# A change to a kernel

A Trainium2 kernel in Tile for eight cores. Each change is traced through the code before it is run; then its result is given, and at the end why.

## The reference

~~~python
import math
import jax, jax.numpy as jnp
from jax import lax
import numpy as np
D_MODEL = 2048
BATCH = 1
SEQ = 256
DEPTH = 1
MEM_LEN = 256
D_ATTN = D_MODEL // 2
D_POOL = D_MODEL - D_ATTN
DIFF_HEAD_DIM = 128
N_DIFF_HEADS = D_ATTN // (2 * DIFF_HEAD_DIM)
D_IN = 3 * D_ATTN + D_POOL
POOL_WINDOWS = (2, 4, 8, 16)
N_POOL_GROUPS = len(POOL_WINDOWS)
POOL_GROUP_DIM = D_POOL // N_POOL_GROUPS
N_XATTN_HEADS = 4
XATTN_HEAD_DIM = D_MODEL // N_XATTN_HEADS
D_FF = -(-8 * D_MODEL // (3 * 256)) * 256
Q_BLOCK = 128
EPS = 1e-6
NEG_INF = -1e30
kernel_name = "hymba_diffattn_pool_hybrid"
def _lambda_init(layer_idx):
    return 0.8 - 0.6 * math.exp(-0.3 * layer_idx)
def _rmsnorm(x, g):
    x32 = x.astype(jnp.float32)
    y = x32 * lax.rsqrt(jnp.mean(x32 * x32, axis=-1, keepdims=True) + EPS)
    return (y * g.astype(jnp.float32)).astype(x.dtype)
def _diff_attention(q, k, v, lam):
    B, S, H, _, d = q.shape
    nb = S // Q_BLOCK
    qh = q.transpose(0, 2, 3, 1, 4)
    kh = k.transpose(0, 2, 3, 1, 4)
    vh = v.transpose(0, 2, 1, 3)
    qb = qh.reshape(B, H, 2, nb, Q_BLOCK, d).transpose(3, 0, 1, 2, 4, 5)
    kpos = jnp.arange(S)
    scale = d ** -0.5
    def block(args):
        i, qi = args
        qpos = i * Q_BLOCK + jnp.arange(Q_BLOCK)
        s = jnp.einsum('bhmqd,bhmkd->bhmqk', qi, kh).astype(jnp.float32) * scale
        s = jnp.where(kpos[None, :] <= qpos[:, None], s, NEG_INF)
        p = jax.nn.softmax(s, axis=-1)
        wgt = p[:, :, 0] - lam * p[:, :, 1]
        return jnp.einsum('bhqk,bhkd->bhqd', wgt.astype(vh.dtype), vh)
    o = lax.map(block, (jnp.arange(nb), qb))
    return o.transpose(1, 0, 3, 2, 4).reshape(B, S, H, 2 * d)
def _multiscale_pool(u, w, scale):
    B, S, C = u.shape
    u32 = u.astype(jnp.float32)
    cs = jnp.concatenate([jnp.zeros((B, 1, C), jnp.float32), jnp.cumsum(u32, axis=1)], axis=1)
    csg = cs.reshape(B, S + 1, N_POOL_GROUPS, POOL_GROUP_DIM)
    ug = u32.reshape(B, S, N_POOL_GROUPS, POOL_GROUP_DIM)
    t = jnp.arange(S)
    outs = []
    for g, wl in enumerate(POOL_WINDOWS):
        upper = csg[:, 1:, g]
        lower = jnp.concatenate([jnp.zeros((B, wl - 1, POOL_GROUP_DIM), jnp.float32),
                                 csg[:, :S - wl + 1, g]], axis=1)
        cnt = jnp.minimum(t + 1, wl).astype(jnp.float32)[None, :, None]
        outs.append((upper - lower) / cnt - ug[:, :, g])
    pooled = jnp.stack(outs, axis=2).astype(u.dtype)
    mixed = jnp.einsum('bsgc,gcd->bsgd', pooled, w)
    return mixed.reshape(B, S, C) * scale
def _cross_attention(h, m, wq, wkv, wo):
    B, S, _ = h.shape
    M = m.shape[1]
    q = (h @ wq).reshape(B, S, N_XATTN_HEADS, XATTN_HEAD_DIM)
    kv = (m @ wkv).reshape(B, M, 2, N_XATTN_HEADS, XATTN_HEAD_DIM)
    k, v = kv[:, :, 0], kv[:, :, 1]
    s = jnp.einsum('bshd,bmhd->bhsm', q, k).astype(jnp.float32) * (XATTN_HEAD_DIM ** -0.5)
    p = jax.nn.softmax(s, axis=-1).astype(v.dtype)
    o = jnp.einsum('bhsm,bmhd->bshd', p, v).reshape(B, S, D_MODEL)
    return o @ wo
def _swiglu(h, w_gate, w_up, w_down):
    return (jax.nn.silu(h @ w_gate) * (h @ w_up)) @ w_down
def setup_float32(seed: int = 0) -> dict:
    key = jax.random.key(0)
    ks = jax.random.split(key, 24)
    def nrm(k, shape, s):
        return jax.random.normal(k, shape, jnp.float32) * s
    def gain(k, shape):
        return 1.0 + 0.02 * jax.random.normal(k, shape, jnp.float32)
    return {
        "x": nrm(ks[0], (BATCH, SEQ, D_MODEL), 1.0),
        "mem": nrm(ks[1], (BATCH, MEM_LEN, D_MODEL), 1.0),
        "norm_mix": gain(ks[2], (DEPTH, D_MODEL)),
        "w_in": nrm(ks[3], (DEPTH, D_MODEL, D_IN), D_MODEL ** -0.5),
        "lambda_q1": nrm(ks[4], (DEPTH, DIFF_HEAD_DIM), 0.1),
        "lambda_k1": nrm(ks[5], (DEPTH, DIFF_HEAD_DIM), 0.1),
        "lambda_q2": nrm(ks[6], (DEPTH, DIFF_HEAD_DIM), 0.1),
        "lambda_k2": nrm(ks[7], (DEPTH, DIFF_HEAD_DIM), 0.1),
        "subln": gain(ks[8], (DEPTH, 2 * DIFF_HEAD_DIM)),
        "pool_w": nrm(ks[9], (DEPTH, N_POOL_GROUPS, POOL_GROUP_DIM, POOL_GROUP_DIM), POOL_GROUP_DIM ** -0.5),
        "pool_scale": gain(ks[10], (DEPTH, D_POOL)),
        "w_o": nrm(ks[11], (DEPTH, D_MODEL, D_MODEL), D_MODEL ** -0.5),
        "norm_xattn": gain(ks[12], (DEPTH, D_MODEL)),
        "norm_mem": gain(ks[13], (DEPTH, D_MODEL)),
        "wq_x": nrm(ks[14], (DEPTH, D_MODEL, D_MODEL), D_MODEL ** -0.5),
        "wkv_x": nrm(ks[15], (DEPTH, D_MODEL, 2 * D_MODEL), D_MODEL ** -0.5),
        "wo_x": nrm(ks[16], (DEPTH, D_MODEL, D_MODEL), D_MODEL ** -0.5),
        "norm_ffn": gain(ks[17], (DEPTH, D_MODEL)),
        "w_gate": nrm(ks[18], (DEPTH, D_MODEL, D_FF), D_MODEL ** -0.5),
        "w_up": nrm(ks[19], (DEPTH, D_MODEL, D_FF), D_MODEL ** -0.5),
        "w_down": nrm(ks[20], (DEPTH, D_FF, D_MODEL), D_FF ** -0.5),
        "norm_final": gain(ks[21], (D_MODEL,)),
    }
def reference_float32(x, mem, norm_mix, w_in, lambda_q1, lambda_k1, lambda_q2, lambda_k2,
              subln, pool_w, pool_scale, w_o, norm_xattn, norm_mem, wq_x, wkv_x,
              wo_x, norm_ffn, w_gate, w_up, w_down, norm_final):
    B, S, _ = x.shape
    for l in range(DEPTH):
        lam_init = _lambda_init(l)
        h = _rmsnorm(x, norm_mix[l])
        proj = h @ w_in[l]
        q = proj[..., :D_ATTN].reshape(B, S, N_DIFF_HEADS, 2, DIFF_HEAD_DIM)
        k = proj[..., D_ATTN:2 * D_ATTN].reshape(B, S, N_DIFF_HEADS, 2, DIFF_HEAD_DIM)
        v = proj[..., 2 * D_ATTN:3 * D_ATTN].reshape(B, S, N_DIFF_HEADS, 2 * DIFF_HEAD_DIM)
        u = proj[..., 3 * D_ATTN:]
        lam = (jnp.exp(jnp.sum(lambda_q1[l].astype(jnp.float32) * lambda_k1[l].astype(jnp.float32)))
               - jnp.exp(jnp.sum(lambda_q2[l].astype(jnp.float32) * lambda_k2[l].astype(jnp.float32)))
               + lam_init)
        o_attn = _diff_attention(q, k, v, lam)
        o_attn = (_rmsnorm(o_attn, subln[l]) * (1.0 - lam_init)).reshape(B, S, D_ATTN)
        o_pool = _multiscale_pool(u, pool_w[l], pool_scale[l])
        x = x + jnp.concatenate([o_attn, o_pool], axis=-1) @ w_o[l]
        hx = _rmsnorm(x, norm_xattn[l])
        m = _rmsnorm(mem, norm_mem[l])
        x = x + _cross_attention(hx, m, wq_x[l], wkv_x[l], wo_x[l])
        hf = _rmsnorm(x, norm_ffn[l])
        x = x + _swiglu(hf, w_gate[l], w_up[l], w_down[l])
    return _rmsnorm(x, norm_final)
_drawn_inputs = setup_float32
def setup_float32(seed=0):
    import zlib
    import numpy as np
    out = dict(_drawn_inputs(seed))
    spreads = {}
    factors = {'norm_mix': 2.795,
     'lambda_q1': 7.738,
     'subln': 6.254,
     'pool_scale': 5.693,
     'norm_xattn': 8.0,
     'norm_mem': 8.0,
     'norm_ffn': 4.758,
     'norm_final': 2.764}
    for name, (base, spread) in spreads.items():
        noise = np.random.default_rng([zlib.crc32(name.encode()), seed]).standard_normal(out[name].shape)
        drawn = base * np.exp(spread * noise) if base else spread * noise
        out[name] = __import__('jax').numpy.asarray(drawn.astype(out[name].dtype))
    for name, factor in factors.items():
        out[name] = (out[name] * factor).astype(out[name].dtype)
    return out
def setup_inputs():
    return {k: jnp.asarray(v).astype(jnp.bfloat16) for k, v in setup_float32(0).items()}
def reference(**inputs):
    out = reference_float32(**{k: v.astype(jnp.float32) for k, v in inputs.items()})
    return jax.tree.map(lambda v: v.astype(jnp.bfloat16), out)
~~~

## The kernel

This version passes the check below. Parts that the changes do not touch are left out, as marked.

~~~python
import math
import numpy as np
import ml_dtypes
from concourse import mybir
import concourse.bass as bass
from concourse.libnrt import get_dma_mask_from_physical, logical_to_physical_core_id
GROUP = [list(range(8))]
EPS = 1e-6
ALL = ("core_a", "core_b", "hbm")
AF = mybir.ActivationFunctionType
OP = mybir.AluOpType
AX = mybir.AxisListType
ET = mybir.EngineType
def input_shard_spec():
    return {
        "x": (None, None, ALL),
        "mem": (None, None, ALL),
        "norm_mix": (None, ALL),
        "norm_mem": (None, ALL),
        "norm_xattn": (None, ALL),
        "norm_ffn": (None, ALL),
        "norm_final": (ALL,),
# ... lines 23 to 29 left out
def _consts():
# ... lines 31 to 33 left out
    for r in range(8):
# ... lines 35 to 37 left out
        for i in range(2):
# ... lines 39 to 44 left out
            A = np.where((s <= t) & (s > t - wl), 1.0 / cnt, 0.0) - (s == t)
            outh[r, :, i * 128:(i + 1) * 128] = A
        out[r, :, 256] = 1.0 - j
        out[r, :, 257] = j
    return out.astype(ml_dtypes.bfloat16), outh.astype(np.float16)
def kernel(tc, ins, outs):
    nc = tc.nc
    bf = mybir.dt.bfloat16
# ... lines 53 to 55 left out
    KB = 1024
# ... lines 57 to 59 left out
    with tc.sbuf_pool(name="sb", bufs=1) as sb, tc.psum_pool(name="ps", bufs=4) as pp:
        cur = [108 * KB]
        def at(off, shape, dt, name):
            return sb.tile(shape, dt, name=name, tag=name, offset=off)
        def new(shape, dt, name):
            n = 4 if dt == f32 else 2
            for s in shape[1:]:
                n *= s
            n = (n + 31) // 32 * 32
            t = at(cur[0], shape, dt, name)
            cur[0] += n
            assert cur[0] <= 200 * KB, (name, cur[0])
            return t
        def bank(dt=f32, tag="bk"):
            return pp.tile([128, 512 if dt == f32 else 1024], dt, name="bank", tag=tag)
        def acc():
            return bank(f32, "acc")
        xs = at(0, [128, 2, 256], bf, "xs")
        ms = at(1 * KB, [128, 2, 256], bf, "ms")
        XTt = [at(8 * KB, [128, 8, 128], hf, "XT00"), at(10 * KB, [128, 8, 128], hf, "XT01"), at(12 * KB, [128, 8, 256], hf, "XT1")]
        XT = [[XTt[0][:], XTt[1][:]], [XTt[2][:, :, 0:128], XTt[2][:, :, 128:256]]]
        MT = [at((24 + 4 * z) * KB, [128, 8, 256], hf, f"MT{z}") for z in range(2)]
        wi = at(32 * KB, [128, 2, 2, 8, 256], bf, "wi")
        wk = at(48 * KB, [128, 2, 8, 256], bf, "wk")
        wv = at(56 * KB, [128, 2, 8, 256], bf, "wv")
        wo = at(76 * KB, [128, 16, 256], bf, "wo")
        wq = at(84 * KB, [128, 16, 256], bf, "wq")
        wox = at(92 * KB, [128, 16, 256], bf, "wox")
        Exs = new([128, 8, 4], bf, "Exs")
        Ems = new([128, 8, 4], bf, "Ems")
        E1p = new([128, 8, 256], hf, "E1p")
        E1a = new([128, 8, 256], hf, "E1a")
        E2a = new([128, 8, 256], hf, "E2a")
        E2b = new([128, 8, 256], hf, "E2b")
        E2s = new([128, 8, 4], bf, "E2s")
        E3 = [[new([128, 8, 128], bf, f"E3{c}{s}") for s in range(2)] for c in range(2)]
        E4a = new([128, 8, 256], bf, "E4a")
        E4b = new([128, 8, 256], bf, "E4b")
        E4s = new([128, 8, 4], bf, "E4s")
        E5 = [new([128, 8, 256], bf, f"E5{i}") for i in range(5)] + [new([128, 8, 256], bf, "E55")]
        E6 = [new([128, 8, w], bf, f"E6{c}") for c, w in enumerate((258, 130, 130))]
        ORA = new([128, 2, 512], hf, "ORA")
        ORB = new([128, 2, 512], hf, "ORB")
        Kr = new([128, 2, 256], hf, "Kr")
        PTr = new([128, 2, 128], hf, "PTr")
        qR = new([128, 2, 128], hf, "qR")
        cst = new([128, 258], bf, "cst")
        idt = new([128, 128], bf, "idt")
        csth = new([128, 256], hf, "csth")
        idh = new([128, 128], hf, "idh")
        mask = cst[:, 0:256]
        ident = idt[:]
        Apool = csth[:, 0:128], csth[:, 128:256]
        identh = idh[:]
        grow = new([12, 128], bf, "grow")
        gmx = new([128, 4], bf, "gmx")
        gT = new([128, 48], f32, "gT")
        gF = new([128, 256], bf, "gF")
        pw = new([128, 2, 256], bf, "pw")
        ones = new([128, 128], f32, "ones")
        onesb = new([128, 128], bf, "onesb")
        o2048 = new([128, 1], bf, "o2048")
        small = new([128, 96], f32, "small")
        sqa = new([128, 256], bf, "sqa")
        sqd = new([128, 256], bf, "sqd")
        diag = new([128, 2, 128], f32, "diag")
# ... lines 126 to 129 left out
        sc = [0]
        def col(n=1):
            c = small[:, sc[0]:sc[0] + n]
            sc[0] += n
            return c
        SYNC = mybir.DependencyInfo(mybir.DependencyClass.Sync, mybir.DependencyReason.DATA)
        V, A, G, PE = nc.vector, nc.scalar, nc.gpsimd, nc.tensor
        recv = [*XTt, *MT, Exs, Ems, E1p, E1a, E2a, E2b, E2s, *E3[0], *E3[1], E4a, E4b, E4s, *E5, *E6, Kr, qR, PTr]
        x, mem = ins["x"], ins["mem"]
        wz = new([128, 256], bf, "wz")
        V.memset(onesb[:], 1.0)
        V.memset(wz[:], 0.0)
        G.affine_select(idt[:], onesb[:], [[1, 128]], OP.is_equal, 0.0, base=0, channel_multiplier=-1)
        nc.sync.dma_start(out=xs[:], in_=x[0].rearrange("(t p) f -> p t f", p=128))
        nc.scalar.dma_start(out=gmx[:, 0:2], in_=ins["norm_mix"][0].rearrange("(c p) -> p c", p=128))
        nc.scalar.dma_start(out=ms[:], in_=mem[0].rearrange("(t p) f -> p t f", p=128))
# ... lines 146 to 149 left out
        with tc.collective(replica_groups=GROUP, shared_outs=[t[:] for t in recv] + [ORA[:, 1, :], ORB[:, 1, :]], sems=37) as cc, \
                tc.manual_schedule():
            S = list(cc.sems)
            si = [0]
            L = S[36]
            sent = [0]
            def chip(arm):
                me = arm.logical % 8
                ph = [logical_to_physical_core_id(arm.logical - me + r, arm.node_id_4) for r in range(8)]
                return me, ph, [get_dma_mask_from_physical(ph[me], p) for p in ph]
            def mcast(dst, src):
                s = S[si[0]]
# ... lines 162 to 171 left out
                sent[0] += 16
                return lambda: cc.wait_inc(s, 64, acquire=[dst])
            def bcast(dst, src, pat="R p f -> S p R f"):
                s = S[si[0]]
                si[0] += 1
                inc = cc.remote_dma_broadcast_einops(dst, src, remote_sem=s, repeat=pat)
                return lambda: cc.wait_inc(s, inc, acquire=[dst])
            def pairx(parts):
                ws = []
                for _ in parts:
                    ws.append(S[si[0]])
                    si[0] += 1
                for arm in tc.SwitchCoreId([ET.Pool], n=128):
                    ph = logical_to_physical_core_id(arm.logical ^ 1, arm.node_id_4)
                    for s, (dst, src) in zip(ws, parts):
                        cc.remote_dma(dst, src, remote_sem=s, pid=ph % 8, routing_id=arm.pa.rid, dma_engine_mask=0xffff, local_sem=L)
                sent[0] += 16 * len(parts)
                return [lambda s=s, dst=dst: cc.wait_inc(s, 16, acquire=[dst]) for s, (dst, src) in zip(ws, parts)]
            def ld(out_, in_, after=None, eng=nc.sync):
                i = eng.dma_start(out=out_, in_=in_)
                if after is not None:
                    tc.add_manual_dep(getattr(i, "ins", i), getattr(after, "ins", after).name, SYNC, reason="pace")
                return i
            own = bass.ds(pid * 256, 256)
            A.preload_act_table_set("natural_log_exp_and_others")
            wiv = ins["w_in"][0].rearrange("(r z p) (s c) -> p r z s c", z=2, p=128, s=2)
            def ld_wi(z, s, q, after=None):
                ld(wi[:, z, s, 4 * q:4 * q + 4, :], wiv[:, 4 * q:4 * q + 4, z, s, bass.ds(j * 1024 + h * 256, 256)], after=after)
            wov = ins["w_o"][0].rearrange("(k p) c -> p k c", p=128)
            def ld_wo(q, n, after=None):
                ld(wo[:, 4 * q:4 * q + 4 * n, :], wov[:, 4 * q:4 * q + 4 * n, :], after=after)
            wqv = ins["wq_x"][0].rearrange("(r z p) c -> p r z c", p=128, z=2)
            wqt = wq[:].rearrange("p (r z) c -> p r z c", z=2)
            def ld_wq(z, r0, r1, after=None):
                ld(wqt[:, r0:r1, z, :], wqv[:, r0:r1, z, :], after=after)
            ld_wi(0, 0, 0)
            ld_wi(0, 0, 1)
            wkvv = ins["wkv_x"][0].rearrange("(r z p) (s c) -> p r z s c", z=2, p=128, s=2)
            def ld_kv(s, z, q, after=None):
                ld((wk, wv)[s][:, z, 4 * q:4 * q + 4, :], wkvv[:, 4 * q:4 * q + 4, z, s, own], after=after)
            def warm(n):
                b = bank()
                for _ in range(n):
                    PE.matmul(b[:, 0:256], wz[:, 0:128], wz[:], start=True, stop=True)
            warm(4)
            V.memset(ones[:], 1.0)
            V.tensor_copy(idh[:], idt[:])
            V.memset(o2048[:], 1.0 / 2048.0)
            epsc, epsd, l08 = col(1), col(1), col(1)
            V.memset(epsc, EPS)
            V.memset(epsd, EPS / 256.0)
            V.memset(l08, math.log(0.8))
            f0 = col(2)
            mhalf = col(1)
            V.memset(mhalf, -0.5)
            def rsqrt(o_, i_, by16=False, bias=0.0):
                A.activation(o_, i_, AF.Ln, bias=epsd if by16 else epsc, scale=1.0 / 256.0 if by16 else 1.0)
                return A.activation(o_, o_, AF.Exp, scale=-0.5, bias=bias)
            def part_sq(src):
                p = col(2)
                A.activation(sqa[:], src[:, 0, :], AF.Square, scale=2048.0 ** -0.5, accum_out=p[:, 0:1])
                V.scalar_tensor_tensor(sqd[:], src[:, 1, :], 1.0 / 2048.0, src[:, 1, :], OP.mult, OP.mult, accum_out=p[:, 1:2])
                return p
            def send_sq(p, Es, hl):
                V.tensor_copy(hl[:, 0:2], p)
                V.tensor_tensor(hl[:, 2:4], p, hl[:, 0:2], OP.subtract)
                return bcast(Es[:], hl[:])
            def rstd(E, by16):
                ss, rs = col(2), col(2)
                V.reduce_sum(ss, E[:].rearrange("p r (l t) -> p t l r", l=2), AX.XY)
                rsqrt(rs, ss, by16)
                return rs
            def rowb(rs, c=1.0, out_=None):
                for t in range(2):
                    V.tensor_scalar(diag[:, t, :], ident, rs[:, t:t + 1], None, OP.mult)
                b = bank()
                for t in range(2):
                    PE.matmul(b[:, t * 128:(t + 1) * 128], ones[:], diag[:, t, :], start=True, stop=True)
                A.activation((out_ or rsB)[:], b[:, 0:256], AF.Copy, scale=c)
            def xpose(src, z):
                b = bank(bf)
                for t in range(2):
                    PE.transpose(b[:, t * 128:(t + 1) * 128], src[:, t, z * 128:(z + 1) * 128], ident)
                return b
            xsT = new([128, 2, 2, 128], hf, "xsT")
            hlx = new([128, 4], bf, "hlx")
# ... lines 258 to 261 left out
            for z in range(2):
                b = xpose(xs, z)
                V.tensor_scalar(xsT[:, z, 0, :], b[:, 0:128], gT[:, z:z + 1], None, OP.mult)
                gi = A.activation(xsT[:, z, 1, :], b[:, 128:256], AF.Copy, scale=gT[:, z:z + 1])
                if z == 0:
                    for t in range(2):
# ... lines 268 to 270 left out
            wx.append(send_sq(part_sq(xs), Exs, hlx))
            ld_wi(1, 0, 0, after=gi)
            ld_wi(1, 0, 1)
            ld(cst[:], cdram[bass.ds(pid, 1), :, :].rearrange("a p f -> p (a f)"))
            for z in range(2):
                for q in range(2):
                    ld_wi(z, 1, q)
            ld(gmx[:, 2:4], ins["norm_mem"][0].rearrange("(c p) -> p c", p=128), eng=G)
            for i, n in enumerate(("lambda_q1", "lambda_q2", "lambda_k1", "lambda_k2")):
                ld(grow[8 + i:9 + i, :], ins[n][0:1, :], eng=G)
            for n, r in (("subln", 4), ("norm_xattn", 0), ("norm_ffn", 2)):
                ld(grow[r:r + 2, :], ins[n][0].rearrange("(a b) -> a b", b=128), eng=G)
            ld(grow[6:8, :], ins["pool_scale"][0, bass.ds(h * 256, 256)].rearrange("(a b) -> a b", b=128), eng=G)
            warm(6)
            bqk = [acc(), acc()]
            bvu = [acc(), acc()]
            def sp2(ap):
                return ap.rearrange("p (t f) -> p t f", f=128)
            def mm_qk(z, r0, r1, ts, ms_=(0, 1)):
                for t in ts:
                    for m in ms_:
                        for r in range(r0, r1):
                            PE.matmul(bqk[m][:, t * 128:(t + 1) * 128], wi[:, z, 0, r, m * 128:(m + 1) * 128], XT[z][t][:, r, :],
                                      start=z == 0 and r == 0 and t == 0, stop=z == 1 and r == 7 and t == 1)
            def mm_vu(z, r0, r1):
                for t in range(2):
                    for r in range(r0, r1):
                        PE.matmul(bvu[t][:, 0:256], XT[z][t][:, r, :], wi[:, z, 1, r, :], start=z == 0 and r == 0, stop=z == 1 and r == 7)
            for w in wx:
# ... lines 300 to 306 left out
            for m in range(2):
                mm_qk(1, 4, 8, (0, 1), (m,))
                gi = V.tensor_tensor(ORA[:, 0, m * 256:(m + 1) * 256], bqk[m][:, 0:256], rsB[:], OP.mult)
                if m == 0:
                    gi0 = gi
            (w_a,) = pairx([(ORA[:, 1, :], ORA[:, 0, :])])
            ld(csth[:], hdram[bass.ds(pid, 1), :, :].rearrange("a p f -> p (a f)"), after=gi0)
            ld(pw[:], ins["pool_w"][0, bass.ds(h, 1), :, :].rearrange("a (t p) f -> p (a t) f", p=128))
            for q in range(2):
                ld_kv(0, 0, q)
            ld_wo(2, 2)
            V.tensor_scalar(gT[:, 16:18], gmx[:, 2:4], 1.0 / 16.0, None, OP.mult)
            bmt = [xpose(ms, z) for z in range(2)]
            A.activation(msT[:, 0, :], bmt[0][:, 0:256], AF.Copy, scale=gT[:, 16:17])
            w_m0 = mcast(MT[0][:], msT[:, 0, :])
            V.tensor_scalar(msT[:, 1, :], bmt[1][:, 0:256], gT[:, 17:18], None, OP.mult)
# ... lines 323 to 327 left out
            P = at(100 * KB, [128, 2, 256], hf, "P")
            mx, sm, rc = col(2), col(2), col(2)
            oraf = ORA[:].rearrange("p a f -> p (a f)")
            orbf = ORB[:].rearrange("p a f -> p (a f)")
# ... lines 332 to 340 left out
            for m in range(2):
                V.reduce_max(mx[:, m:m + 1], bs[m][:, 0:256], AX.X, negate=True)
                A.activation(P[:, m, :], bs[m][:, 0:256], AF.Exp, bias=mx[:, m:m + 1], scale=1.0, accum_out=sm[:, m:m + 1])
            gp = bank(bf)
            PE.transpose(gp[:, 0:12], grow[:], ident[0:12, 0:12])
            V.tensor_copy(gT[:, 34:44], gp[:, 2:12])
            V.tensor_scalar(gT[:, 32:34], gp[:, 0:2], 1.0 / 16.0, None, OP.mult)
            ls, le, nlam = col(2), col(2), col(1)
            lsb = new([128, 4], bf, "lsb")
            V.tensor_tensor(ls, gT[:, 40:42], gT[:, 42:44], OP.mult)
            V.tensor_copy(lsb[:, 0:2], ls)
            V.tensor_tensor(lsb[:, 2:4], ls, lsb[:, 0:2], OP.subtract)
            rsm = rstd(Ems, True)
            mm_vu(1, 0, 4)
# ... lines 355 to 373 left out
            kvb = [acc() for _ in range(4)]
            def proj_k(z, r0, r1):
                for t in range(2):
                    for r in range(r0, r1):
                        PE.matmul(kvb[t][:, 0:256], wk[:, z, r, t * 128:(t + 1) * 128], MT[z][:, r, :], start=z == 0 and r == 0, stop=z == 1 and r == 7)
            def proj_v(z, r0, r1):
                for r in range(r0, r1):
                    for t in range(2):
                        PE.matmul(kvb[2 + t][:, 0:256], MT[z][:, r, t * 128:(t + 1) * 128], wv[:, z, r, :], start=z == 0 and r == 0, stop=z == 1 and r == 7)
# ... lines 383 to 433 left out
            def ssqs(sq_, hl, Es):
                bq2 = bank()
                for t in range(2):
                    for c in range(2):
                        PE.matmul(bq2[:, t:t + 1], sq_[:, c, t * 128:(t + 1) * 128], o2048[:], start=c == 0, stop=c == 1)
                V.tensor_copy(hl[:, 0:2], bq2[:, 0:2])
                gi = V.tensor_tensor(hl[:, 2:4], bq2[:, 0:2], hl[:, 0:2], OP.subtract)
                return bcast(Es[:], hl[:]), gi
# ... lines 442 to 445 left out
            def p2(ct, att, hs):
                E, k0 = (E1av, 0) if att else (E1pv, 8)
                for hh in hs:
                    for d in range(2):
                        PE.matmul(bb[ct][:, 0:256], wo[:, k0 + 2 * hh + d, ct * 128:(ct + 1) * 128], E[:, 4 * hh + d:4 * hh + d + 3:2, :],
                                  start=False, stop=att == 1 and hh == 3 and d == 1)
# ... lines 452 to 467 left out
            proj_k(1, 0, 4)
            w, gi = ssqs(sq2, hl2, E2s)
            ws.append(w)
            for ct in range(2):
                A.copy(x1[:, ct, :], bb[ct][:, 0:256])
                V.tensor_scalar(x1g[:, ct, :], x1[:, ct, :], gT[:, 34 + ct:35 + ct], None, OP.mult)
            for w in ws:
                w()
            ld_wq(1, 4, 8, after=gM_)
            ld_kv(0, 1, 1, after=gi)
            for q in range(2):
                ld_kv(1, 0, q, after=gi)
            woxv = ins["wo_x"][0].rearrange("(r z p) c -> p r z c", p=128, z=2)
            woxt = wox[:].rearrange("p (r z) c -> p r z c", z=2)
            def ld_wox(q, after=None):
                ld(woxt[:, :, q, :], woxv[:, :, q, :], after=after)
            qL = at(16 * KB, [128, 2, 128], hf, "qL")
            qS = new([128, 2, 128], hf, "qS")
            qb = [bank() for _ in range(2)]
            for c, E in enumerate((E2a, E2b)):
                for r in range(8):
                    for d in range(2):
                        PE.matmul(qb[d][:, 0:256], wq[:, 2 * r + c, d * 128:(d + 1) * 128], E[:, r, 0:256],
                                  start=c == 0 and r == 0, stop=c == 1 and r == 7)
            for d in range(2):
                gi = V.tensor_copy(qS[:, d, :], qb[d][:, bass.ds(jo * 128, 128)])
                A.copy(qL[:, d, :], qb[d][:, bass.ds(j * 128, 128)])
            (w_q,) = pairx([(qR[:], qS[:])])
# ... lines 496 to 499 left out
            for t in range(2):
                gi = V.tensor_tensor(Ko[:, t, :], kvb[t][:, 0:256], rsBm[:], OP.mult)
            ld_wox(0, after=gi)
            ld_wox(1)
            (w_k,) = pairx([(Kr[:], Ko[:])])
            rs2 = rstd(E2s, True)
            scl, scl2 = col(1), col(1)
            V.tensor_scalar(scl, rs2[:, 0:1], f0[:, 0:1], 512.0 ** -0.5, OP.mult, OP.mult)
            V.tensor_scalar(scl2, rs2[:, 1:2], f0[:, 1:2], 512.0 ** -0.5, OP.mult, OP.mult)
            V.tensor_tensor(scl, scl, scl2, OP.add)
            proj_v(0, 0, 6)
            w_k()
# ... lines 512 to 514 left out
            uv = ins["w_up"][0].rearrange("(r z p) c -> p r z c", p=128, z=2)
            def ld_gu(i, k, up, r0, r1, after=None):
                c0, c1 = ((0, 256), (256, 704))[i]
                ld(gu[i][:, up, :, :].rearrange("p (r z) c -> p r z c", z=2)[:, r0:r1, k, :], (uv if up else gv)[:, r0:r1, k, c0:c1], after=after)
            bS = bank()
            for d in range(4):
                kk = Ko[:, d, :] if d < 2 else Kr[:, d - 2, :]
                qq = qL[:, d, :] if d < 2 else qR[:, d - 2, :]
                PE.matmul(bS[:, 0:256], qq, kk, start=d == 0, stop=d == 3)
            mx2, sm2 = col(1), col(1)
            V.reduce_max(mx2, bS[:, 0:256], AX.X)
            V.tensor_scalar(mx2, mx2, scl, -1.0, OP.mult, OP.mult)
            px = at(18 * KB, [128, 256], hf, "px")
            pn = at(18 * KB + 512, [128, 256], hf, "pn")
            A.activation(px[:], bS[:, 0:256], AF.Exp, bias=mx2, scale=scl, accum_out=sm2)
            V.reciprocal(sm2, sm2)
            V.tensor_scalar(pn[:], px[:], sm2, None, OP.mult)
# ... lines 532 to 536 left out
            pT = new([128, 2, 128], hf, "pT")
            gi = V.tensor_copy(pT[:], sp2(bt3[:, 0:256]))
            (w_p,) = pairx([(PTr[:], pT[:])])
            ld_gu(0, 0, 0, 0, 4, after=gi)
            proj_v(1, 5, 8)
            Vo = new([128, 2, 256], hf, "Vo")
            A.activation(Vo[:, 0, :], kvb[2][:, 0:256], AF.Copy, scale=rsm[:, 0:1])
            V.tensor_scalar(Vo[:, 1, :], kvb[3][:, 0:256], rsm[:, 1:2], None, OP.mult)
            M3 = at(20 * KB, [128, 2, 2, 128], bf, "M3")
            b3 = [[bank(), bank()] for _ in range(2)]
            ws = []
            for s, pt in ((0, pT), (1, PTr)):
                if s == 1:
                    w_p()
                for c in range(2):
# ... lines 552 to 555 left out
                    else:
                        gi = A.copy(M3[:, c, s, :], b3[s][c][:, 0:128])
                    ws.append(bcast(E3[c][s][:], M3[:, c, s, :]))
            for w in ws:
                w()
            ld_gu(0, 0, 0, 4, 8, after=gi)
            ld_gu(0, 1, 0, 0, 4)
            x2 = at(84 * KB, [128, 2, 256], f32, "x2")
# ... lines 564 to 567 left out
            b4 = [bank(), bank()]
            for n, (c, s, ct) in enumerate(((0, 0, 0), (0, 0, 1), (1, 0, 0), (0, 1, 0), (1, 1, 0), (1, 0, 1), (0, 1, 1), (1, 1, 1))):
                for r in range(8):
                    cs = (s + r) % 2 * 128
# ... lines 572 to 574 left out
            for ct in range(2):
                gi = V.scalar_tensor_tensor(M4[:, ct, :], b4[ct][:, 0:256], gT[:, 34 + ct:35 + ct], x1g[:, ct, :], OP.mult, OP.add)
                ws.append(bcast((E4a, E4b)[ct][:], M4[:, ct, :]))
            for ct in range(2):
                V.tensor_tensor(x2[:, ct, :], b4[ct][:, 0:256], x1[:, ct, :], OP.add)
                A.activation(sq2[:, ct, :], x2[:, ct, :], AF.Square)
            for w in ws:
                w()
            ld_gu(0, 1, 0, 4, 8, after=gi)
            for q in range(2):
                ld_gu(0, 0, 1, 4 * q, 4 * q + 4)
            E4 = (E4a, E4b)
            gs = at(24 * KB, [128, 3, 256], f32, "gs")
            us = at(27 * KB, [128, 2, 256], f32, "us")
            sg = at(29 * KB, [128, 3, 256], f32, "sg")
            hid = at(88 * KB, [128, 6, 256], bf, "hid")
            def gated(i, bg, n=128):
                V.tensor_tensor(gs[0:n, i % 3, :], bg, rsB[0:n, :], OP.mult)
                A.activation(sg[0:n, i % 3, :], gs[0:n, i % 3, :], AF.Silu)
            def hidden(i, bu, n=128):
                V.tensor_tensor(us[0:n, i % 2, :], bu, rsB[128 - n:128, :], OP.mult)
                gi = V.tensor_tensor(hid[0:n, i, :], us[0:n, i % 2, :], sg[0:n, i % 3, :], OP.mult)
                (mcast if i < 2 else bcast)(E5[i][0:n, :, :], hid[0:n, i, :])()
                return gi
            def prj(b, ws_, c):
                for r in range(8):
                    PE.matmul(b[:, 0:256], ws_(2 * r + c), E4[c][:, r, 0:256], start=c == 0 and r == 0, stop=c == 1 and r == 7)
            def wsel(q, up, c0):
                return lambda k: (gu[0] if q == 0 else gu[1])[:, up, k, c0:c0 + 128]
            if True:
                if True:
                    bg, bu = [acc(), acc()], [acc(), acc()]
                    q = 0
                    prj(bg[0], wsel(q, 0, 0), 0)
                    w, gs_ = ssqs(sq2, hl4, E4s)
                    for ct in range(2):
                        A.copy(x2b[:, ct, :], x2[:, ct, :])
                    w()
                    ld_gu(0, 1, 1, 0, 8, after=gs_)
                    for up in range(2):
                        for k in range(2):
                            for rh in range(2):
                                ld_gu(1, k, up, 4 * rh, 4 * rh + 4)
                    wd = at(0, [128, 5, 8, 256], bf, "wd")
                    wdl = at(20 * KB, [128, 4, 256], bf, "wdl")
                    wdv = ins["w_down"][0].rearrange("(R f) c -> R f c", f=704)
                    for i in range(4):
                        ld(wd[:, i, :, :], wdv[:, i * 128:(i + 1) * 128, :].rearrange("R p c -> p R c"))
                    prj(bg[1], wsel(q, 0, 128), 0)
                    parts = [(0, 0, 256), (1, 0, 128), (1, 128, 256)]
                    by = [bank() for _ in parts]
                    for n, (t, c0, c1) in enumerate(parts):
                        for ct in range(c0 // 128, c1 // 128):
                            PE.matmul(by[n][:, ct * 128 - c0:(ct + 1) * 128 - c0], x2b[:, ct, t * 128:(t + 1) * 128], ident, start=ct * 128 == c0, stop=False)
                    for z in range(2):
                        prj(bg[z], wsel(q, 0, z * 128), 1)
            rs4 = rstd(E4s, False)
            for z in range(2):
                prj(bu[z], wsel(0, 1, z * 128), 0)
            rowb(rs4)
            A.preload_act_table_set("silu_and_others")
            for z in range(2):
                gated(z, bg[z][:, 0:256])
            for t in E6:
                V.memset(t[:], 0.0)
            for z in range(2):
                prj(bu[z], wsel(0, 1, z * 128), 1)
                hidden(z, bu[z][:, 0:256])
            gc = at(100 * KB, [128, 16, 128], bf, "gc")
            def gcpy(up, k):
                V.tensor_copy(gc[:, k::2, up * 64:(up + 1) * 64], gu[1][:, up, k::2, 384:448])
            bg = [acc(), acc(), acc()]
            for c in range(2):
                for z in range(3):
                    prj(bg[z], wsel(1, 0, z * 128), c)
                    if c == 1:
                        gated(2 + z, bg[z][:, 0:256])
            gcpy(0, 0)
            gcpy(0, 1)
            gcpy(1, 0)
            bu = []
            for c in range(2):
                for z in range(3):
                    if c == 0:
                        bu.append(acc())
                    prj(bu[z], wsel(1, 1, z * 128), c)
                    if c == 1:
                        if z == 0:
                            gcpy(1, 1)
                        gi = hidden(2 + z, bu[z][:, 0:256])
                        if z == 0:
                            ld(wd[:, 4, :, :], wdv[:, 512:640, :].rearrange("R p c -> p R c"), after=gi)
                            for two in range(2):
                                ld(wdl[64 * two:64 * two + 64, :, :], wdv[two::2, 640:704, :].rearrange("R p c -> p R c"))
                            ld(gF[:], ins["norm_final"][:].unsqueeze(0).to_broadcast([128, 256]))
            bl2 = acc()
            for c in range(2):
                prj(bl2, lambda k: gc[:, k, :], c)
            gated(5, bl2[0:64, 0:256], 64)
            hidden(5, bl2[64:128, 0:256], 64)
            A.preload_act_table_set("natural_log_exp_and_others")
            def down(n, i):
                t, c0, c1 = parts[n]
                for r in range(8 if i < 5 else 4):
                    w = wd[:, i, r, c0:c1] if i < 5 else wdl[:, r, c0:c1]
                    PE.matmul(by[n][:, 0:c1 - c0], E5[i][:, r if i < 5 else 2 * r, t * 128:(t + 1) * 128], w, start=False, stop=i == 5 and r == 3)
            for n, i in ((0, 0), (1, 0), (2, 0), (0, 1), (1, 1), (2, 1), (0, 2), (1, 2), (0, 3), (1, 3)):
                down(n, i)
            M6 = [at(82 * KB + 544 * n, [128, c1 - c0 + 2], bf, f"M6{n}") for n, (t, c0, c1) in enumerate(parts)]
            yo = at(92 * KB, [128, 2, 8, 256], bf, "yo")
            p6 = col(4)
            V.memset(M6[2][:, 129:130], 0.0)
            V.tensor_copy(E5[5][64:128, 0::2, :], E5[5][0:64, 1::2, :])
            def send_y(n):
                t, c0, c1 = parts[n]
                w = c1 - c0
                tot = p6[:, n:n + 1]
                A.activation(sqa[:, 0:w], by[n][:, 0:w], AF.Square, scale=2048.0 ** -0.5, accum_out=tot)
                V.tensor_tensor(M6[n][:, 0:w], by[n][:, 0:w], gF[:, c0:c1], OP.mult)
                V.tensor_copy(M6[n][:, w:w + 1], tot)
                if n < 2:
                    V.tensor_tensor(M6[n][:, w + 1:w + 2], tot, M6[n][:, w:w + 1], OP.subtract)
                s = S[si[0]]
                si[0] += 1
                for arm in tc.SwitchCoreId([ET.Pool], n=128):
                    me, ph, ms_ = chip(arm)
                    es = [e for e in range(16) if ms_[0] >> e & 1][:8]
                    cc.remote_dma_fused([bass.RemoteDMATransfer(
                        dma_engine_mask=sum(1 << e for e in es), src=bass.Src(M6[n][:]),
                        dsts=[bass.Dst(E6[n][:, me], rid=arm.pa.rid, pnc=ph[0] % 8, write_sem=s.sem)])], local_sem=L)
                    if me == 0:
                        cc.wait_inc(s, 64, acquire=[E6[n][:]])
                sent[0] += 8
                return lambda: None
            ssy = col(3)
            down(0, 4)
            down(0, 5)
            w_y = send_y(0)
            down(1, 4)
            down(1, 5)
            w_y1 = send_y(1)
            for i in range(2, 6):
                down(2, i)
            w_y2 = send_y(2)
            w_y()
            V.reduce_sum(ssy[:, 0:1], E6[0][:, :, 256:258], AX.XY)
            V.tensor_scalar(ssy[:, 0:1], ssy[:, 0:1], EPS, None, OP.add)
            G.tensor_tensor(ssy[:, 0:1], ssy[:, 0:1], mhalf, OP.pow)
            w_y1()
            V.reduce_sum(ssy[:, 1:2], E6[1][:, :, 128:130], AX.XY)
            V.tensor_scalar(ssy[:, 1:2], ssy[:, 1:2], EPS, None, OP.add)
            V.tensor_scalar(yo[:, 0, 0:4, :], E6[0][:, 0:4, 0:256], ssy[:, 0:1], None, OP.mult)
            w_y2()
            V.reduce_sum(ssy[:, 2:3], E6[2][:, :, 128:129], AX.XY)
            V.tensor_tensor(ssy[:, 2:3], ssy[:, 2:3], ssy[:, 1:2], OP.add)
            G.tensor_tensor(ssy[:, 2:3], ssy[:, 2:3], mhalf, OP.pow)
            V.tensor_scalar(yo[:, 0, 4:8, :], E6[0][:, 4:8, 0:256], ssy[:, 0:1], None, OP.mult)
            cc.wait_inc(L, sent[0], acquire_for_writing=[ORA[:, 0, :]], block_collective=True)
            for p, r0, r1 in ((0, 0, 3), (1, 0, 3), (0, 3, 5), (1, 3, 8)):
                V.tensor_scalar(yo[:, 1, r0:r1, 128 * p:128 * p + 128], E6[1 + p][:, r0:r1, 0:128], ssy[:, 2:3], None, OP.mult)
            A.activation(yo[:, 1, 5:8, 0:128], E6[1][:, 5:8, 0:128], AF.Copy, scale=ssy[:, 2:3])
        for t, r0, r1, eng in ((0, 0, 4, nc.sync), (0, 4, 8, nc.sync), (1, 0, 3, nc.sync), (1, 3, 8, nc.scalar)):
            eng.dma_start(out=out[0, t * 128:(t + 1) * 128, r0 * 256:r1 * 256], in_=yo[:, t, r0:r1, :].rearrange("p r f -> p (r f)"))
~~~

## The check

Each version is built for the chip and then run in the instruction-level simulator with its race detector on. The run must end, and the outputs must be finite and agree with the reference within bounds. A version can fail by a data race, a semaphore race, a deadlock, NaN or inf, wrong values, a read of memory that it has not written, or a refusal by the build. The simulator fills memory that was never written with NaN and refuses most reads of bytes that still belong to an earlier tile. Tile gives a tile its slot at its first write; tiles of one tag take their slots in the order in which the code first writes them, while other ready work may be reordered; a deadlock over slots is found when the kernel is built.

## Change 1, to the kernel above

~~~diff
--- before.py
+++ after.py
@@ -97,7 +97,7 @@
         E4b = new([128, 8, 256], bf, "E4b")
         E4s = new([128, 8, 4], bf, "E4s")
         E5 = [new([128, 8, 256], bf, f"E5{i}") for i in range(5)] + [new([128, 8, 256], bf, "E55")]
-        E6 = [new([128, 8, w], bf, f"E6{c}") for c, w in enumerate((258, 130, 130))]
+        E6 = [new([128, 8, w], f32, f"E6{c}") for c, w in enumerate((129, 65, 65))]
         ORA = new([128, 2, 512], hf, "ORA")
         ORB = new([128, 2, 512], hf, "ORB")
         Kr = new([128, 2, 256], hf, "Kr")
@@ -222,8 +222,6 @@
             V.memset(epsd, EPS / 256.0)
             V.memset(l08, math.log(0.8))
             f0 = col(2)
-            mhalf = col(1)
-            V.memset(mhalf, -0.5)
             def rsqrt(o_, i_, by16=False, bias=0.0):
                 A.activation(o_, i_, AF.Ln, bias=epsd if by16 else epsc, scale=1.0 / 256.0 if by16 else 1.0)
                 return A.activation(o_, o_, AF.Exp, scale=-0.5, bias=bias)
@@ -590,7 +588,7 @@
             hid = at(88 * KB, [128, 6, 256], bf, "hid")
             def gated(i, bg, n=128):
                 V.tensor_tensor(gs[0:n, i % 3, :], bg, rsB[0:n, :], OP.mult)
-                A.activation(sg[0:n, i % 3, :], gs[0:n, i % 3, :], AF.Silu)
+                return A.activation(sg[0:n, i % 3, :], gs[0:n, i % 3, :], AF.Silu)
             def hidden(i, bu, n=128):
                 V.tensor_tensor(us[0:n, i % 2, :], bu, rsB[128 - n:128, :], OP.mult)
                 gi = V.tensor_tensor(hid[0:n, i, :], us[0:n, i % 2, :], sg[0:n, i % 3, :], OP.mult)
@@ -618,8 +616,6 @@
                     wd = at(0, [128, 5, 8, 256], bf, "wd")
                     wdl = at(20 * KB, [128, 4, 256], bf, "wdl")
                     wdv = ins["w_down"][0].rearrange("(R f) c -> R f c", f=704)
-                    for i in range(4):
-                        ld(wd[:, i, :, :], wdv[:, i * 128:(i + 1) * 128, :].rearrange("R p c -> p R c"))
                     prj(bg[1], wsel(q, 0, 128), 0)
                     parts = [(0, 0, 256), (1, 0, 128), (1, 128, 256)]
                     by = [bank() for _ in parts]
@@ -648,7 +644,10 @@
                 for z in range(3):
                     prj(bg[z], wsel(1, 0, z * 128), c)
                     if c == 1:
-                        gated(2 + z, bg[z][:, 0:256])
+                        gi = gated(2 + z, bg[z][:, 0:256])
+                        if z == 0:
+                            for i in range(3):
+                                ld(wd[:, i, :, :], wdv[:, i * 128:(i + 1) * 128, :].rearrange("R p c -> p R c"), after=gi)
             gcpy(0, 0)
             gcpy(0, 1)
             gcpy(1, 0)
@@ -663,7 +662,8 @@
                             gcpy(1, 1)
                         gi = hidden(2 + z, bu[z][:, 0:256])
                         if z == 0:
-                            ld(wd[:, 4, :, :], wdv[:, 512:640, :].rearrange("R p c -> p R c"), after=gi)
+                            for i in (3, 4):
+                                ld(wd[:, i, :, :], wdv[:, i * 128:(i + 1) * 128, :].rearrange("R p c -> p R c"), after=gi)
                             for two in range(2):
                                 ld(wdl[64 * two:64 * two + 64, :, :], wdv[two::2, 640:704, :].rearrange("R p c -> p R c"))
                             ld(gF[:], ins["norm_final"][:].unsqueeze(0).to_broadcast([128, 256]))
@@ -678,22 +678,16 @@
                 for r in range(8 if i < 5 else 4):
                     w = wd[:, i, r, c0:c1] if i < 5 else wdl[:, r, c0:c1]
                     PE.matmul(by[n][:, 0:c1 - c0], E5[i][:, r if i < 5 else 2 * r, t * 128:(t + 1) * 128], w, start=False, stop=i == 5 and r == 3)
-            for n, i in ((0, 0), (1, 0), (2, 0), (0, 1), (1, 1), (2, 1), (0, 2), (1, 2), (0, 3), (1, 3)):
+            for n, i in ((0, 0), (0, 1), (1, 0), (0, 2), (1, 1), (0, 3), (1, 2), (0, 4), (1, 3)):
                 down(n, i)
-            M6 = [at(82 * KB + 544 * n, [128, c1 - c0 + 2], bf, f"M6{n}") for n, (t, c0, c1) in enumerate(parts)]
+            M6 = [at(82 * KB + 544 * n, [128, (c1 - c0) // 2 + 1], f32, f"M6{n}") for n, (t, c0, c1) in enumerate(parts)]
             yo = at(92 * KB, [128, 2, 8, 256], bf, "yo")
-            p6 = col(4)
-            V.memset(M6[2][:, 129:130], 0.0)
             V.tensor_copy(E5[5][64:128, 0::2, :], E5[5][0:64, 1::2, :])
             def send_y(n):
                 t, c0, c1 = parts[n]
                 w = c1 - c0
-                tot = p6[:, n:n + 1]
-                A.activation(sqa[:, 0:w], by[n][:, 0:w], AF.Square, scale=2048.0 ** -0.5, accum_out=tot)
-                V.tensor_tensor(M6[n][:, 0:w], by[n][:, 0:w], gF[:, c0:c1], OP.mult)
-                V.tensor_copy(M6[n][:, w:w + 1], tot)
-                if n < 2:
-                    V.tensor_tensor(M6[n][:, w + 1:w + 2], tot, M6[n][:, w:w + 1], OP.subtract)
+                A.activation(sqa[:, 0:w], by[n][:, 0:w], AF.Square, scale=2048.0 ** -0.5, accum_out=M6[n][:, w // 2:w // 2 + 1])
+                V.tensor_tensor(M6[n][:, 0:w // 2].bitcast(bf), by[n][:, 0:w], gF[:, c0:c1], OP.mult)
                 s = S[si[0]]
                 si[0] += 1
                 for arm in tc.SwitchCoreId([ET.Pool], n=128):
@@ -707,31 +701,29 @@
                 sent[0] += 8
                 return lambda: None
             ssy = col(3)
-            down(0, 4)
+            E6v = [t[:].bitcast(bf) for t in E6]
             down(0, 5)
             w_y = send_y(0)
             down(1, 4)
             down(1, 5)
             w_y1 = send_y(1)
-            for i in range(2, 6):
+            for i in range(6):
                 down(2, i)
             w_y2 = send_y(2)
-            w_y()
-            V.reduce_sum(ssy[:, 0:1], E6[0][:, :, 256:258], AX.XY)
-            V.tensor_scalar(ssy[:, 0:1], ssy[:, 0:1], EPS, None, OP.add)
-            G.tensor_tensor(ssy[:, 0:1], ssy[:, 0:1], mhalf, OP.pow)
-            w_y1()
-            V.reduce_sum(ssy[:, 1:2], E6[1][:, :, 128:130], AX.XY)
+            def tots(n, w):
+                V.reduce_sum(ssy[:, n:n + 1], E6[n][:, :, w // 2], AX.X)
+            tots(0, 256)
+            rsqrt(ssy[:, 0:1], ssy[:, 0:1])
+            tots(1, 128)
             V.tensor_scalar(ssy[:, 1:2], ssy[:, 1:2], EPS, None, OP.add)
-            V.tensor_scalar(yo[:, 0, 0:4, :], E6[0][:, 0:4, 0:256], ssy[:, 0:1], None, OP.mult)
-            w_y2()
-            V.reduce_sum(ssy[:, 2:3], E6[2][:, :, 128:129], AX.XY)
-            V.tensor_tensor(ssy[:, 2:3], ssy[:, 2:3], ssy[:, 1:2], OP.add)
-            G.tensor_tensor(ssy[:, 2:3], ssy[:, 2:3], mhalf, OP.pow)
-            V.tensor_scalar(yo[:, 0, 4:8, :], E6[0][:, 4:8, 0:256], ssy[:, 0:1], None, OP.mult)
+            for q in range(2):
+                V.tensor_scalar(yo[:, 0, 4 * q:4 * q + 4, :], E6v[0][:, 4 * q:4 * q + 4, 0:256], ssy[:, 0:1], None, OP.mult)
+            tots(2, 128)
+            A.activation(ssy[:, 2:3], ssy[:, 2:3], AF.Ln, bias=ssy[:, 1:2])
+            A.activation(ssy[:, 2:3], ssy[:, 2:3], AF.Exp, scale=-0.5)
             cc.wait_inc(L, sent[0], acquire_for_writing=[ORA[:, 0, :]], block_collective=True)
-            for p, r0, r1 in ((0, 0, 3), (1, 0, 3), (0, 3, 5), (1, 3, 8)):
-                V.tensor_scalar(yo[:, 1, r0:r1, 128 * p:128 * p + 128], E6[1 + p][:, r0:r1, 0:128], ssy[:, 2:3], None, OP.mult)
-            A.activation(yo[:, 1, 5:8, 0:128], E6[1][:, 5:8, 0:128], AF.Copy, scale=ssy[:, 2:3])
-        for t, r0, r1, eng in ((0, 0, 4, nc.sync), (0, 4, 8, nc.sync), (1, 0, 3, nc.sync), (1, 3, 8, nc.scalar)):
+            for p, r0, r1 in ((0, 0, 3), (1, 0, 3), (0, 3, 5), (1, 3, 5), (1, 5, 8)):
+                V.tensor_scalar(yo[:, 1, r0:r1, 128 * p:128 * p + 128], E6v[1 + p][:, r0:r1, 0:128], ssy[:, 2:3], None, OP.mult)
+            A.activation(yo[:, 1, 5:8, 0:128], E6v[1][:, 5:8, 0:128], AF.Copy, scale=ssy[:, 2:3])
+        for t, r0, r1, eng in ((0, 0, 4, nc.sync), (0, 4, 8, nc.sync), (1, 0, 3, nc.sync), (1, 3, 5, nc.sync), (1, 5, 8, nc.scalar)):
             eng.dma_start(out=out[0, t * 128:(t + 1) * 128, r0 * 256:r1 * 256], in_=yo[:, t, r0:r1, :].rearrange("p r f -> p (r f)"))
~~~

### Trace

1. The hunks, in order.
 - `E6`: bf16 widths 258/130/130 become f32 129/65/65.
 - `mhalf` and its memset go.
 - `gated` returns its Silu instruction.
 - The four early `wd` loads go. `wd[0..2]` load after `gated(2)`; `wd[3..4]` load after `hidden(2)`.
 - The `down` order changes.
 - `M6` becomes f32 of 129/65/65. `p6` and the `M6[2]` pad memset go.
 - `send_y` writes its total straight into `M6` and its products through `bitcast(bf)`.
 - The tail uses `tots`, Ln/Exp instead of `pow`, and `E6v` views. The `w_y` calls go.
 - The last `yo` scaling and stores are cut 3/2/3.

2. Bytes of `E6`. Before: 2*8*258 = 4128 and 2*8*130 = 2080. After: 4*8*129 = 4128 and 4*8*65 = 2080. `new` gives the same sizes, so every later offset stays. `small` loses `mhalf` and `p6` columns, so it only shrinks. Space closes.

3. `M6` offsets. 82 KB + 544n, row bytes 516, 260, 260. The last ends at 83968 + 1088 + 260 = 85316, below 84 KB = 86016 where `x2` starts. 544 is a multiple of 4, so the f32 operands are aligned. The region was `wo`'s, last read in `p2`, far earlier.

4. Is all of `M6[n]` written before the remote send reads it? For n=0, w=256: the products fill f32 words 0..127, as 256 bf16 values, and `accum_out` fills word 128. That is 129 of 129. For n=1 and 2, w=128: words 0..63, then word 64, 65 of 65. The old column 129 of `M6[2]` no longer exists, so dropping its memset leaves no hole. The two writers, Scalar and Vector, touch disjoint bytes.

5. Operand rules in `send_y`. The Square reads f32 PSUM and writes `sqa` in SBUF, with an f32 `[128,1]` accumulator in SBUF. The multiply has one PSUM input and `gF` from SBUF; its output is bf16 in SBUF. The Trainium skill's limits on narrow writes concern PSUM outputs, and this one is SBUF. Square and multiply both read bank `by[n]`; Tile serializes two engines on one bank within a tensor. Legal.

6. The transfer: for n=0 `src=bass.Src(M6[n][:])` is [128,129] f32, and `E6[n][:, me]` is [128,129] f32. Widths and dtypes agree for each n, so no cast is asked for. The increment stays 8 engines per sender and 8 senders, 64, as `cc.wait_inc(s, 64, acquire=[E6[n][:]])` expects. `sent[0] += 8` is untouched, and no other send was added or removed, so the wait on `L` still matches.

7. Do the deleted `w_y()`, `w_y1()`, `w_y2()` remove a wait? `send_y` ends with `return lambda: None`, so those calls did nothing. The real acquire sits inside `send_y`, which is still called three times, each before the reads of that `E6`. No unordered read follows.

8. Do the bitcast views escape tracking? `E6v` views and `M6` slices have the same tile, address and bytes. `E6v[0]` is [128,8,258], rows of 516 bytes, and columns 0:256 are the bf16 products; bf16 column 256 is where word 128 starts. The layout agrees with step 4. The acquire names the whole tile, so the views lie inside it. The remaining doubt is how the builder treats a bitcast view; no printed line shows a fault.

9. `tots(0, 256)` reduces `E6[0][:, :, 128]`, [128,8], over X to [128,1] f32: the eight cores' totals. n=1 and 2 read word 64. All f32, so no low-precision sum.

10. Arithmetic. Row half 0: `rsqrt` takes Ln(ss + `epsc`), then Exp(-0.5·). Row half 1: `ssy1` = total of part 1 + EPS, and Ln of `ssy2` with bias `ssy1` gives ln(s2 + s1 + EPS). EPS enters once. The 1/2048 is in the Square's scale. Totals are not negative and EPS is added before the Ln, so Ln is finite. `preload_act_table_set("natural_log_exp_and_others")` stands before the `down` calls; the Trainium skill's page on activation tables says that set holds both exp and ln. No Silu follows.

11. Cross-engine order in the tail: `small` columns are written by Vector, then by Scalar, then read by Vector. Tile traces RAW and WAW on those columns. `ssy1` is complete before Scalar's Ln takes it as bias. Nothing closes a loop: Scalar waits for Vector's `tots(2)`, which waits for `E6[2]` and stands behind the `yo[:, 0]` scalings, and these need Scalar's `rsqrt`, which is earlier on Scalar's queue.

12. Coverage of `down`. The loop gives n=0: 0,1,2,3,4 and n=1: 0,1,2,3. After it come (0,5), (1,4), (1,5), then `range(6)` for n=2. Each pair occurs once. `stop` falls at i=5, r=3, last in each group. The groups lie in separate `by` banks, started by the identity matmuls with `start=ct * 128 == c0`. `E5[5][64:128]` is copied before `down(0,5)`.

13. Who writes `wd` before it is read? The first loads, i=0..2, fire at c=1, z=0 of the gate loop; i=3,4 fire at c=1, z=0 of the up loop. All `down` calls come after both. Indices 0..4 are each loaded once. The loop variable `i` shadows nothing used later.

14. Could the later loads hang the sync queue? `ld` puts the DMA behind a Silu of `gated(2)`. That needs `gu[1]` gate weights, whose loads precede on the same queue, and `E4a`/`E4b`, already acquired. The next pair waits for `hidden(2)`, which needs up weights, also queued earlier. `wdl` and `gF` stand behind, read only in `down` and `send_y`. No cycle.

15. Does a tile take `wd`'s 0..20 KB between the old and new first write? Printed tiles written in that window: `gs` 24 KB, `us` 27 KB, `sg` 29 KB, `gc` 100 KB, `hid` 88 KB. None overlaps. Earlier holders (`xs`, `ms`, `XT`, `qL`, `px`, `pn`) were read well before. `gu`'s offset is left out, but its tiles coexisted with a `wd` written earlier still, so the later write narrows the overlap.

16. `mhalf`: its printed readers were the two `pow` lines, both removed. A reader in left-out lines is not shown.

17. `yo[:,1]`: columns 0:128 get rows 0-3, 3-5 from Vector and 5-8 from Scalar; columns 128:256 get 0-3, 3-5, 5-8 from Vector. The stores take rows 0-3, 3-5, 5-8. Everything stored is written, once.

18. Weighing: no fault found. The riskiest new access is the f32 read of `E6[n][:, :, w // 2]`, closed by `accum_out=M6[n][:, w // 2:w // 2 + 1]` and the acquire in `send_y`. Residual doubt lies with the bitcast views. A pass is expected.

Verdict before the run: it passes the check (chance of passing: 86 in 100).

### Result

The version passed the check.

## Why change 1 passed

A near version produced NaN or inf:

~~~text
concourse.bass_interp.WorkerFailure: Worker process crashed during simulation: 2 (exit code 1), 4 (exit code 1), 7 (exit code 1)
Worker 2 raised bass_rust.NonfiniteError: M62_2324 has 1 nan elements, 0.006009615384615385%
(The other workers' errors are in this exception's `raised`, and on stderr.)
~~~

From that version to this one (the hunks that bear on the fault; 3 others are left out):

~~~diff
--- before.py
+++ after.py
@@ -98,5 +98,5 @@
         E4s = new([128, 8, 4], bf, "E4s")
         E5 = [new([128, 8, 256], bf, f"E5{i}") for i in range(5)] + [new([128, 8, 256], bf, "E55")]
-        E6 = [new([128, 8, w], bf, f"E6{c}") for c, w in enumerate((258, 130, 130))]
+        E6 = [new([128, 8, w], f32, f"E6{c}") for c, w in enumerate((129, 65, 65))]
         ORA = new([128, 2, 512], hf, "ORA")
         ORB = new([128, 2, 512], hf, "ORB")
@@ -681,5 +681,5 @@
             for n, i in ((0, 0), (0, 1), (1, 0), (0, 2), (1, 1), (0, 3), (1, 2), (0, 4), (1, 3)):
                 down(n, i)
-            M6 = [at(82 * KB + 544 * n, [128, c1 - c0 + 2], bf, f"M6{n}") for n, (t, c0, c1) in enumerate(parts)]
+            M6 = [at(82 * KB + 544 * n, [128, (c1 - c0) // 2 + 1], f32, f"M6{n}") for n, (t, c0, c1) in enumerate(parts)]
             yo = at(92 * KB, [128, 2, 8, 256], bf, "yo")
             V.tensor_copy(E5[5][64:128, 0::2, :], E5[5][0:64, 1::2, :])
@@ -687,6 +687,6 @@
                 t, c0, c1 = parts[n]
                 w = c1 - c0
-                A.activation(sqa[:, 0:w], by[n][:, 0:w], AF.Square, scale=2048.0 ** -0.5, accum_out=M6[n][:, w:w + 2].bitcast(f32))
-                V.tensor_tensor(M6[n][:, 0:w], by[n][:, 0:w], gF[:, c0:c1], OP.mult)
+                A.activation(sqa[:, 0:w], by[n][:, 0:w], AF.Square, scale=2048.0 ** -0.5, accum_out=M6[n][:, w // 2:w // 2 + 1])
+                V.tensor_tensor(M6[n][:, 0:w // 2].bitcast(bf), by[n][:, 0:w], gF[:, c0:c1], OP.mult)
                 s = S[si[0]]
                 si[0] += 1
@@ -711,5 +712,5 @@
             w_y2 = send_y(2)
             def tots(n, w):
-                V.reduce_sum(ssy[:, n:n + 1], E6[n][:, :, w:w + 2].bitcast(f32), AX.XY)
+                V.reduce_sum(ssy[:, n:n + 1], E6[n][:, :, w // 2], AX.X)
             tots(0, 256)
             rsqrt(ssy[:, 0:1], ssy[:, 0:1])
~~~

The place that could most easily break is the f32 total carried beside bf16 products in one message. The near version kept `M6` as a bf16 tile and wrote the total with `accum_out=M6[n][:, w:w + 2].bitcast(f32)`, so two bf16 elements held the two halves of one f32. The low half is arbitrary mantissa bits; taken as bf16, some patterns have an all-ones exponent and are NaN. The message fits: `M62_2324 has 1 nan elements, 0.006009615384615385%` is 1 of 16640 = 128 * 130, the bf16 shape of `M6[2]`. In f32 terms, 128 * 65 = 8320, the share would be 0.012%. So the check went by the dtype of the view being read, here the send's bf16 `M6[n][:]` with no bitcast, and one stray half-word failed; the sum itself was likely finite.

The line that keeps this version right is `M6 = [at(82 * KB + 544 * n, [128, (c1 - c0) // 2 + 1], f32, f"M6{n}") ...`, with `E6` likewise f32. The total is now a true f32 element. The products become the packed ones: a pair read as f32 takes its exponent from the upper bf16 value, so it is non-finite only if that finite product has an all-ones exponent, which a finite bf16 never has. That rule comes from the message and the number formats.

On a chip. No chip run of this version is shown, and a pass in the simulator leaves that open.

The trace in hindsight. The forecast was right. Steps 4, 6 and 8 carried it: full writes, matching shapes, and views over the same bytes. None asked which dtype the finiteness test uses, the risk that the near version's run exposes; step 8 left it as "how the builder treats a bitcast view". The result settles that doubt for these views.

Step 15's list "Printed tiles written in that window" is slightly wrong: `gc` is first written by `gcpy(0, 0)`, after the gate loop and so after `wd`'s new first write, and the list omits `E5` and `E6`, which `new` places at 108 KB or above. None of these overlaps 0..20 KB, so the finding stands. Step 15 also leans on the unprinted offset of `gu`, and step 16 on unprinted readers of `mhalf`; the pass settles both for the simulator. Step 12 recounts to 18 `down` pairs, each once.

To carry over. When raw f32 bits share a tile with bf16 data, check the dtype of each view through which an instruction or a DMA reads it: through a bf16 view the low half of an f32 can read as NaN, while pairs of finite bf16 values read as f32 stay finite.
